# A change to a kernel

A Trainium2 kernel in raw Bass. Each change is traced through the code before it is run; then its result is given, and at the end why.

## The inputs

From the reference program:

~~~python
D_MODEL = 1024
BATCH = 1
SEQ = 256
DEPTH = 1
D_MIX = D_MODEL
ATTN_HEADS = 8
HEAD_DIM = 64
D_ATTN = ATTN_HEADS * HEAD_DIM
CONV_GROUPS = 8
D_CONV = D_MIX - D_ATTN
CONV_WIDTH = 3
IDX_HEADS = 8
IDX_DIM = 64
MAX_TOPK = 256
Q_BLOCK = 128
PEER_HEADS = 8
PEER_KEYS = 128
PEER_EXPERTS = PEER_KEYS * PEER_KEYS
PEER_HALF = 128
PEER_QDIM = 2 * PEER_HALF
PEER_TOPK = 16
EPS = 1e-6
SPLITS = [D_ATTN, D_ATTN, D_ATTN, D_CONV, D_CONV, D_CONV, IDX_HEADS * IDX_DIM, IDX_DIM, IDX_HEADS]
D_IN = sum(SPLITS)
DEPTH_2 = 2
N_Q_HEADS = 8
N_KV_HEADS = 2
ATTN_WIDTH = N_Q_HEADS * HEAD_DIM
KV_WIDTH = N_KV_HEADS * HEAD_DIM
WINDOW = 128
ATTN_BLOCK = 128
GMLP_GROUPS = 4
GMLP_GROUP_DIM = 128
GMLP_WIDTH = GMLP_GROUPS * GMLP_GROUP_DIM
CHUNK = 128
SPLITS_2 = (ATTN_WIDTH, KV_WIDTH, KV_WIDTH, ATTN_WIDTH,
          GMLP_WIDTH, GMLP_WIDTH, GMLP_WIDTH, D_MODEL, D_MODEL)
IN_WIDTH = sum(SPLITS_2)
ALPHA = (2 * DEPTH_2) ** 0.25
BETA = (8 * DEPTH_2) ** -0.25
LN_EPS = 1e-5
def setup_inputs(seed=0):
    out = dict(first_inputs(seed))
    for name, value in second_inputs(seed + 1).items():
        if name != "x":
            out[name + "_2"] = value
    return out
def setup_inputs(seed=0):
    import zlib
    import numpy as np
    out = dict(_drawn_inputs(seed))
    spreads = {}
    factors = {'norm2_w': 3.552,
     'q_norm_w': 8.0,
     'k_norm_w': 8.0,
     'conv_b': 8.0,
     'attn_out_norm_w': 4.049,
     'conv_out_norm_w': 4.512,
     'b_in_2': 8.0,
     'attn_sinks_2': 58.396,
     'gmlp_ln_g_2': 64.0,
     'gmlp_ln_b_2': 64.0,
     'b_spatial_2': 29.177,
     'b_out_2': 3.041}
    for name, (base, spread) in spreads.items():
        noise = np.random.default_rng([zlib.crc32(name.encode()), seed]).standard_normal(out[name].shape)
        drawn = base * np.exp(spread * noise) if base else spread * noise
        out[name] = __import__('jax').numpy.asarray(drawn.astype(out[name].dtype))
    for name, factor in factors.items():
        out[name] = (out[name] * factor).astype(out[name].dtype)
    return out
~~~

## The kernel

This version passes the check below. Parts that the changes do not touch are left out, as marked.

~~~python
from collections import namedtuple
from contextlib import ExitStack
import concourse.bass as bass
from concourse import mybir
ALU = mybir.AluOpType
ACT = mybir.ActivationFunctionType
AX = mybir.AxisListType.X
F32 = mybir.dt.float32
F32R = mybir.dt.float32r
I32 = mybir.dt.int32
U32 = mybir.dt.uint32
P = 128
# ... lines 13 to 15 left out
KC = D // P
# ... lines 17 to 34 left out
PAIRS = SLOTS - LOW_SLOTS
AHEAD = 2
EXPERTS = 4
N1W, N2W, B_ADA, CONV_W, CONV_B, ATT_W, CNV_W, Q_W, K_W, COLS = 0, 8, 16, 64, 76, 80, 84, 88, 89, 90
BQ, BK, BV, BUG, BZG, BZA, LCOLS = 0, 4, 5, 6, 10, 14, 18
GROUP_ROW = 512
def halves(name, n=512, chunks=KC, width=256):
    return [(name, at, min(width, n - at), chunks) for at in range(0, n, width)]
UNITS_1 = halves("iq") + [("idx", 0, 136, KC)]
for name in ("q", "k", "v", "cc", "cx", "cb"):
    UNITS_1 += halves(name)
UNITS_1 += halves("out", D)
MIX_UNITS = len(UNITS_1)
def queries_of(h):
    return ("wq", h * 2 * KEYS, 2 * KEYS, KC)
def keys_of(h):
    return ("sub", h * 2 * KEYS, 4 * KEYS, 1)
for h in range(0, EXPERT_HEADS, 2):
    UNITS_1 += [queries_of(h)] + ([queries_of(1)] if h == 0 else []) + [keys_of(h)] + ([queries_of(h + 1)] if h else [])
def columns_of(name, n):
    return [("columns", name, at, 0) for at in range(0, n, 2 * P)]
def rows_of(name, n, chunks):
    return [("rows", name, at, k) for at in range(0, n, 512) for k in range(0, chunks, 4)]
UNITS_2 = rows_of("vg", 512, KC) + columns_of("q", 512) + columns_of("kv", 2 * P) + columns_of("ug", 512) + columns_of("zg", 512) + \
    columns_of("za", 512) + rows_of("ga", D, KC) + rows_of("gg", D, KC) + rows_of("ba", D, HC) + rows_of("bg", D, HC) + rows_of("out", D, KC)
N1, N2 = len(UNITS_1), len(UNITS_2)
Piece = namedtuple("Piece", "unit column chunks place")
def pieces(units):
    out, place = [], 0
    for n, (name, at, width, chunks) in enumerate(units, BATCH):
        for j in range(width // P):
            out.append(Piece(n, j * P, chunks, place))
# ... lines 67 to 73 stand in the diff
assert len(LO_1) == len(PIECES_1)
def ada_column(n):
    return n if n >= 2 * KC else n // 2 + (KC if n % 2 == 0 else 0)
def raw_turn(n):
    return n - (n > OWN_UNIT)
def raw_unit(turn):
    return turn + (turn >= OWN_UNIT)
def starts(units):
    at = [0]
    for _, _, width, chunks in units:
        at.append(at[-1] + width * chunks)
    return at
AT_1 = starts(UNITS_1)
GROUP = 4
Use = namedtuple("Use", "name pieces tile owner")
def uses_of_layer():
    out, piece = [], 0
    def columns(name, n, owner="a"):
        nonlocal piece
        for _ in range(n):
            out.append(Use(name, (piece, piece + 1), None, owner))
            piece += 2
    def rows(name, n, chunks):
        nonlocal piece
        for _ in range(n):
            out.extend(Use(name, tuple(range(piece, piece + chunks // 2)), t, "d") for t in range(NT))
            piece += chunks // 2
    rows("vg", 1, KC)
    columns("q", 2)
    columns("kv", 1)
    columns("ug", 1)
    out.append(Use("vt", (), None, "a"))
# ... lines 106 to 160 left out
        self.n += 1
        ins.then_inc(self.sem, 1)
    def wait(self, back=0):
        self.eng.wait_ge(self.sem, self.n - back)
    def link(self, ins):
        self.mark(ins)
        self.wait()
def build(nc, a, out):
    ctx = ExitStack()
    with ctx:
        def sb(name, shape, dt=F32):
            return ctx.enter_context(nc.sbuf_tensor(name, shape, dt))
        def sem(name):
            return ctx.enter_context(nc.semaphore(name))
        wring = sb("wring", [P, RING, WUNIT])
        with ExitStack() as rounded_parts:
            whi, wlo = [rounded_parts.enter_context(nc.sbuf_tensor(n, [P, PRING, WPIECE], F32R)) for n in ("whi", "wlo")]
            xh, xl, yh, yl = [rounded_parts.enter_context(nc.sbuf_tensor(n, [P, KC, T], F32R)) for n in ("xh", "xl", "yh", "yl")]
        low_pairs = sb("low_pairs", [P, LOW_SLOTS, 2 * D])
        SPARE_AT = 7936
        with ExitStack() as spare_stack:
            spare_stack.enter_context(nc.sbuf_tensor("to_spare", [P, SPARE_AT], F32))
            spare_parts = spare_stack.enter_context(nc.sbuf_tensor("spare_parts", [P, 4, WPIECE], F32R))
        rows = sb("rows", [P, PAIRS, 2 * D])
        xT = sb("xT", [P, KC, T])
        hT = sb("hT", [P, KC, T])
        work = sb("work", [P, 8192])
        wsT = sb("wsT", [P, LAYERS * 4, P])
        pq = sb("pq", [P, 2, 2, T])
        sink = sb("sink", [P, LAYERS, HEADS])
        cols = sb("cols", [P, COLS])
# ... lines 192 to 197 stand in the diff
        mean = sb("mean", [P, P])
        blk = sb("blk", [P, P])
        rstd = sb("rstd", [P, T])
        smax = sb("smax", [P, NT, HEADS])
        ssum = sb("ssum", [P, NT, HEADS])
        ssink = sb("ssink", [P, NT, HEADS])
        warm = sb("warm", [P, 1])
        qk_root_, inv_q, inv_k = sb("qk_root_", [P, 2, NT * HEADS]), sb("inv_q", [P, NT, HEADS]), sb("inv_k", [P, NT * HEADS])
        inv_k_T, qk_weight = sb("inv_k_T", [P, P]), sb("qk_weight", [P, 1])
        ystat = sb("ystat", [P, NT, 2])
        top8 = sb("top8", [P, NT, 8])
        bn = sb("bn", [P, NT, 6])
        mv = sb("mv", [P, NT, 2])
        bn2 = sb("bn2", [P, NT, 2, 6])
        mv2 = sb("mv2", [P, NT, 2])
        flat = rows[:, :, :].rearrange("p r d -> p (r d)")
        class Area:
            def __init__(self, ap, at=0):
                self.ap, self.at = ap, at
            def take(self, n):
                self.at += n
                assert self.at <= self.ap.shape[1]
                return self.ap[:, self.at - n:self.at]
        r1 = Area(flat)
        ada = r1.take(ADA_RING * D).rearrange("p (s d) -> p s d", s=ADA_RING)
        p_buf = [r1.take(HEADS * P), r1.take(HEADS * T)]
        pt_buf = [r1.take(HEADS * P), r1.take(HEADS * T)]
        cbc = r1.take(D)
        y_place = Area(low_pairs[:, 6:, :].rearrange("p s d -> p (s d)"))
        sq = y_place.take(KC * T).rearrange("p (c t) -> p c t", t=T)
        cc = y_place.take(HC * T).rearrange("p (c t) -> p c t", t=T)
# ... lines 229 to 260 left out
        expert = [w3.take(PICKS).bitcast(I32) for _ in range(EXPERTS)]
        negtop = w3.take(1)
        gate = [w3.take(PICKS) for _ in range(EXPERTS)]
        gate_sum = [w3.take(1) for _ in range(EXPERTS)]
        gate_inv = [w3.take(1) for _ in range(EXPERTS)]
        dots = [w3.take(PICKS) for _ in range(2)]
        act_dots = [w3.take(PICKS) for _ in range(2)]
        weight = [w3.take(PICKS) for _ in range(2)]
        assert w3.at <= 4096
        count16 = sb("count16", [P, PICKS], I32)
# ... lines 271 to 309 left out
        aux = ctx.enter_context(nc.psum_tensor("aux", [P, 6, 512], F32))
        peer_sum = [aux[:, 2 + 2 * t:4 + 2 * t, :].rearrange("p b n -> p (b n)") for t in range(NT)]
        h2_tok = [pj[:, :, :].rearrange("p b n -> p (b n)"), aux[:, 0:2, :].rearrange("p b n -> p (b n)")]
        x_loaded, c_loaded, cols_loaded, par_loaded = sem("x_loaded"), sem("c_loaded"), sem("cols_loaded"), sem("par_loaded")
        w_loaded, own_unit_loaded = [sem(f"w_loaded{s}") for s in range(RING)], sem("own_unit_loaded")
        ada_loaded = [sem(f"ada_loaded{s}") for s in range(ADA_RING)]
        ada_used = sem("ada_used")
        last_ada_loaded, last_ada_used = sem("last_ada_loaded"), sem("last_ada_used")
        pool_chain, dve_chain, act_chain = sem("pool_chain"), sem("dve_chain"), sem("act_chain")
        const_ready = sem("const_ready")
# ... lines 320 to 322 left out
        mod_ready = sem("mod_ready")
# ... lines 324 to 378 left out
        def chunk_out(m, width=T):
            b, j, _, _ = SEATS_1[m]
# ... lines 381 to 384 left out
        def done(units, token_major):
            n, out = 0, []
            for name, at, width, _ in units:
# ... lines 388 to 398 left out
        def bank_free(pe, m):
            b, j, first, _ = SEATS_1[m]
# ... lines 401 to 511 left out
        def _(sp):
            sp.dma_start(xT[:, :, :], a["xT"].rearrange("c p t -> p c t")).then_inc(x_loaded, 16)
            def load_ada(n):
                if n >= ADA_RING:
                    sp.wait_ge(ada_used, n - ADA_RING + 1)
# ... lines 517 to 580 left out
                        was, q = divmod(unit - RING - N1, N2)
                        wait_lo(sp, was, 2 * q)
                        wait_lo(sp, was, 2 * q + 1)
                    s = raw_turn(unit) % RING
                    sp.dma_start(wring[:, s, :], a["w2"][l, n]).then_inc(w_loaded[s], 16)
            for t in range(NT):
                for c in range(2):
                    sp.wait_ge(x_normed, (LAYERS - 1) * 2 * NT + 2 * t + c + 1)
                    sp.dma_start(out[tile_of(t), half(c)], res[:, t, half(c)]).then_inc(stored, 16)
            sp.wait_ge(stored, 16 * 2 * NT)
        @block.gpsimd
        def _(pool):
            chain = Chain(pool, pool_chain)
            pool.memset(eps[:, 0:1], RMS_EPS).then_inc(const_ready, 1)
            pool.memset(eps[:, 1:2], LN_EPS).then_inc(const_ready, 1)
            pool.memset(ones[:, :], 1.0).then_inc(const_ready, 1)
            pool.memset(mean[:, :], 1.0 / D).then_inc(const_ready, 1)
            chain.link(pool.memset(ident[:, :], 0.0))
            pool.affine_select(out=ident[:, :], in_=ident[:, :], compare_op=ALU.not_equal, fill=1.0, base=0,
                               pattern=[[-1, P]], channel_multiplier=1).then_inc(const_ready, 1)
            chain.link(pool.memset(blk[:, :], 1.0))
            pool.affine_select(out=blk[:, 0:DH], in_=blk[:, 0:DH], compare_op=ALU.is_ge, fill=0.0, base=DH - 1,
                               pattern=[[0, DH]], channel_multiplier=-1).then_inc(const_ready, 1)
            pool.affine_select(out=blk[:, DH:], in_=blk[:, DH:], compare_op=ALU.is_ge, fill=0.0, base=-DH,
                               pattern=[[0, DH]], channel_multiplier=1).then_inc(const_ready, 1)
            pool.iota(count16[:, :], pattern=[[1, PICKS]], base=0, channel_multiplier=0).then_inc(const_ready, 1)
            pool.memset(u[:, :, 0:2], 0.0).then_inc(const_ready, 1)
            chain.link(pool.memset(spread, 0.0))
            pool.affine_select(out=spread.rearrange("p (c s d) -> p c s d", s=2, d=DH), in_=spread.rearrange("p (c s d) -> p c s d", s=2, d=DH),
                               compare_op=ALU.not_equal, fill=1.0, base=0, pattern=[[2, NT * HC], [1, 2], [0, DH]],
                               channel_multiplier=-1).then_inc(const_ready, 1)
            for t in range(NT):
# ... lines 613 to 624 stand in the diff
            pool.affine_select(out=wsT[:, :, :], in_=wsT[:, :, :], compare_op=ALU.is_ge, fill=0.0, base=0,
                               pattern=[[0, LAYERS * 4], [1, P]], channel_multiplier=-1).then_inc(const_ready, 1)
            base = 4 + 2 + 4 + 4 + NT
            for c in range(HC):
                pool.wait_ge(taken_act, base + 4 + c + 1)
                pool.tensor_tensor(u[:, c, 2:], u[:, c, 2:], cc[:, c, :], ALU.mult).then_inc(u_ready, 1)
            for g in range(NT * EXPERT_HEADS):
                pool.wait_ge(routed, g + 1)
                for j in range(PICKS):
                    n = g * PICKS + j
                    if n == LAST_ADA_SLOT:
                        pool.wait_ge(last_ada_used, KC)
                    if n >= SLOTS:
                        pool.wait_ge(pair_used, n - SLOTS + 1)
                    pool.indirect_dma_start(
                        out=pair(n), out_offset=None, in_=a["peer_uv"],
                        in_offset=bass.IndirectOffsetOnAxis(ap=expert[g % EXPERTS][:, j:j + 1], axis=0)) \
                        .then_inc(pair_loaded[n % SLOTS], 16)
            pool.iota(distance, pattern=[[-1, T]], base=P, channel_multiplier=1).then_inc(bias_iota, 1)
            pool.wait_ge(bias_lin, HEADS)
            chain.link(pool.affine_select(out=bias8[:, :, :], in_=bias8[:, :, :], compare_op=ALU.is_ge, fill=MASKED,
                                          base=P, pattern=[[0, HEADS], [-1, T]], channel_multiplier=1))
            pool.affine_select(out=bias8[:, :, :], in_=bias8[:, :, :], compare_op=ALU.is_ge, fill=MASKED,
                               base=-1, pattern=[[0, HEADS], [1, T]], channel_multiplier=-1).then_inc(bias_ready, 1)
            for l in range(1, LAYERS):
                pool.wait_ge(late_rows_loaded, 16 * (l + 1))
                pool.wait_ge(x_normed, l * 2 * NT)
                for t in range(NT):
                    pool.wait_ge(x_turned, (l - 1) * 2 * NT + 2 * t + 2)
                    chain.link(pool.tensor_scalar(res[:, t, :], res[:, t, :], ALPHA, None, ALU.mult))
                    pool.tensor_tensor(res[:, t, :], res[:, t, :], out_row, ALU.add).then_inc(residual, 1)
        @block.scalar
        def _(act):
            chain = Chain(act, act_chain)
            act.dma_start(cbc, a["c"].partition_broadcast(P).rearrange("p o d -> p (o d)")).then_inc(c_loaded, 16)
# ... lines 660 to 667 stand in the diff
            act.wait_ge(sums, 1)
            nc.scalar.activation(rstd[:, :], aux[:, 0, 0:T], ACT.Sqrt, bias=eps[:, 0:1], scale=1.0 / D).then_inc(std_ready, 1)
            rounded = [0]
            def round_to(n):
                for k in range(rounded[0], n):
# ... lines 673 to 680 stand in the diff
            round_to(2)
            act.dma_start(wsT[:, :, :], a["wsT"].rearrange("g s t -> s g t")).then_inc(par_loaded, 16)
            act.dma_start(sink[:, :, :].rearrange("p l h -> p (l h)"),
                          a["sink"].partition_broadcast(P).rearrange("p o d -> p (o d)")).then_inc(par_loaded, 16)
            act.dma_start(lcol[:, :, :], a["lcol"]).then_inc(par_loaded, 16)
            taken = [0]
            def take(dst, width=T, sq_to=None):
                m = taken[0]
                taken[0] += 1
                chunk_wait(act, m)
                if sq_to is not None:
                    nc.scalar.activation(sq_to, chunk_out(m, width), ACT.Square).then_inc(qk_sq, 1)
                nc.scalar.copy(dst, chunk_out(m, width)).then_inc(taken_act, 1)
            for c in range(4):
                take(iqT[:, c, :])
            take(ikT)
            take(iw[:, :, :].rearrange("p n h -> p (n h)"), width=NT * HEADS)
            round_to(3)
            for b in range(6):
                act.wait_ge(idx_raw, b + 1)
                dst = relu[0][:, b * 512:(b + 1) * 512] if b < 2 else relu[1][:, (b - 2) * 512:(b - 1) * 512]
                nc.scalar.activation(dst, aux[:, b, :], ACT.Relu).then_inc(idx_relu, 1)
            round_to(4)
            for c in range(4):
                take(qn[:, c, :], sq_to=sq[:, c, :])
                if c % 2:
                    round_to(c + 5)
            for c in range(4):
                take(kn[:, c, :], sq_to=sq[:, 4 + c, :])
                if c % 2:
                    round_to(c + 9)
            def qk_root(n):
                act.wait_ge(qk_sum, n + 1)
                nc.scalar.activation(qk_root_[:, n, :], aux[:, n, 0:NT * HEADS], ACT.Sqrt, bias=eps[:, 0:1], scale=1.0 / DH).then_inc(qk_std, 1)
# ... lines 715 to 726 left out
            def exps(s, buf, t, l=None, scale=None):
                act.wait_ge(s["negmax"], at(l, NT, t + 1))
                for h in range(HEADS):
                    nc.scalar.activation(probs(buf, t, h), probs(buf, t, h), ACT.Exp, bias=smax[:, t, h:h + 1],
# ... lines 731 to 754 left out
            for t in range(NT):
                act.wait_ge(att1["y_sq"], t + 1)
                nc.scalar.activation(ystat[:, t, 1:2], ystat[:, t, 0:1], ACT.Sqrt, bias=eps[:, 0:1], scale=1.0 / 512) \
                    .then_inc(att1["y_std"], 1)
            act.wait_ge(conv_sum, 1)
            nc.scalar.activation(rstd[:, :], aux[:, 4, 0:T], ACT.Sqrt, bias=eps[:, 0:1], scale=1.0 / 512).then_inc(conv_std, 1)
            for t in range(NT):
                ts = slice(t * P, (t + 1) * P)
                act.wait_ge(att1["y_turned"], t + 1)
                for c in range(HC):
                    nc.scalar.activation(yaT[:, c, ts], aux[:, 2 + t, c * P:(c + 1) * P], ACT.Copy,
                                         scale=cols[:, ATT_W + c:ATT_W + c + 1]).then_inc(att1["y_done"], 1)
# ... lines 767 to 781 left out
            for t, ts in enumerate(halves_):
                act.wait_ge(sums, 2 + t)
                nc.scalar.activation(rstd[:, ts], aux[:, 2 + t, 0:P], ACT.Sqrt, bias=eps[:, 0:1], scale=1.0 / D).then_inc(std_ready, 1)
            def shift(t):
                for c in range(KC):
                    act.wait_ge(h_scaled, (1 + t) * KC + c + 1)
                    h = hT[:, c, halves_[t]]
                    nc.scalar.activation(h, h, ACT.Identity, bias=mod[:, 3 * KC + c:3 * KC + c + 1]).then_inc(h_ready, 1)
# ... lines 790 to 808 left out
            def gate_exps(g):
                act.wait_ge(routed, g + 1)
                nc.scalar.activation(gate[g % EXPERTS], top, ACT.Exp, bias=negtop, accum_out=gate_sum[g % EXPERTS]).then_inc(gate_exp, 1)
# ... lines 812 to 820 left out
            for g in range(NT * EXPERT_HEADS):
                for k, (first, size) in enumerate(groups_of(g)):
# ... lines 823 to 826 left out
                    for j in range(first, first + size):
                        if g:
                            act.wait_ge(pair_used, (g - 1) * PICKS + j + 1)
                        nc.scalar.activation(diag[:, j, :], ident[:, :], ACT.Copy, scale=weight[g % 2][:, j:j + 1]).then_inc(diag_ready, 1)
# ... lines 831 to 847 left out
            for l in range(LAYERS):
                def col(n):
                    return lcol[:, l, n:n + 1]
                def take_pair(u, dst, func, bias):
                    wait_filled(act, l, u)
                    nc.scalar.activation(dst[0], bank(u)[:, 0:T], func, bias=col(bias[0]))
                    nc.scalar.activation(dst[1], bank(u)[:, T:], func, bias=col(bias[1])).then_inc(emptied["a"], 1)
                def take_columns(name, i, dst, func, bias):
                    take_pair(use(name, i), [dst[:, 2 * i + j, :] for j in range(2)], func, [bias + 2 * i + j for j in range(2)])
# ... lines 857 to 870 left out
                take_columns("q", 0, qT, ACT.Identity, BQ)
                layer_hi(act, l, 8, 9)
                take_columns("q", 1, qT, ACT.Identity, BQ)
                layer_hi(act, l, 10, 11)
                take_pair(use("kv"), [kT, vT], ACT.Identity, [BK, BV])
# ... lines 876 to 896 left out
                for t in range(NT):
                    act.wait_ge(vn_stat, l * NT + (t + 1))
                    nc.scalar.activation(mv[:, t, 1:2], mv[:, t, 1:2], ACT.Sqrt, bias=eps[:, 1:2]).then_inc(vn_std, 1)
# ... lines 900 to 926 left out
                for t in range(NT):
                    act.wait_ge(ln_stat, l * NT + t + 1)
                    nc.scalar.activation(mv2[:, t, 1:2], mv2[:, t, 1:2], ACT.Sqrt, bias=eps[:, 1:2]).then_inc(ln_std, 1)
# ... lines 930 to 936 left out
        def _(pe):
            mm = nc.tensor.matmul
# ... lines 939 to 946 left out
            def by_parts(o, w, x, start=True, stop=True):
                mm(o, w[0], x[0], start=start, stop=False)
                mm(o, w[0], x[1], start=False, stop=False)
                return mm(o, w[1], x[0], start=False, stop=stop)
            def input_parts(ready, count):
                seen = set()
                def chunk_parts(k):
                    if k not in seen:
                        pe.wait_ge(ready, count(k))
                        seen.add(k)
                    return xh[:, k, :], xl[:, k, :]
                return chunk_parts
            def whole(x, n, between=None, done=1):
                for _ in range(n):
                    hi, lo = parts(next_pieces(1))
                    chunks = hi.shape[1]
                    m = chunk[0]
                    chunk[0] += 1
                    bank_free(pe, m)
                    for k in range(chunks):
                        ins = by_parts(chunk_out(m), (hi[:, k, :], lo[:, k, :]), x(k), k == 0, k == chunks - 1)
                        if between:
                            between(k)
                    ins.then_inc(proj, done)
            def token_major(x):
                m = chunk[0]
                chunk[0] += NT
                for half_ in range(2):
                    w = part_pairs(next_pieces(2))
                    for t in range(NT):
                        if half_ == 0:
                            bank_free(pe, m + t)
                        o = chunk_out(m + t, 512)[:, half_ * 256:half_ * 256 + 256]
                        for k in range(KC):
                            ins = by_parts(o.rearrange("p (s n) -> p s n", s=2), [z[:, tile_of(t)] for z in x(k)], w(k),
                                           k == 0, k == KC - 1)
                        if half_ == 1:
                            ins.then_inc(proj, 1)
            def keep_busy(n, b):
                pe.wait_ge(const_ready, 13)
# ... lines 987 to 992 stand in the diff
            ins.then_inc(sums, 1)
            h_in = input_parts(h_split, lambda k: k + 1)
            def warm_up(n):
                for _ in range(n):
                    mm(aux[:, 1, 0:T], ident[:, :], xT[:, 0, :], start=True, stop=True)
            def first_products(k, n):
                pe.wait_ge(h_ready, k + 1)
                w_wait(pe, n)
                w, m = w_slot(n), 2 * n
                for j in range(1 if n == 2 else 2):
                    ins = mm(chunk_out(m + j), w[:, k, j * P:(j + 1) * P], hT[:, k, :], start=(k == 0 and j == 0), stop=(k == KC - 1),
                             skip_group_check=True)
                    if k == KC - 1 and n < 2:
                        ins.then_inc(proj, 1)
                if n == 2:
                    for t in range(NT):
                        ins = mm(chunk_out(m + 1)[:, t * HEADS:(t + 1) * HEADS], hT[:, k, tile_of(t)], w[:, k, P:P + HEADS], start=False, stop=(k == KC - 1),
# ... lines 1010 to 1022 stand in the diff
                for n in range(BATCH):
                    first_products(k, n)
            chunk[0] = BATCH_PIECES + 1
            whole(h_in, 1)
            pe.wait_ge(taken_act, 6)
            for t in range(NT):
                for h in range(HEADS):
                    r = slice(64 * (h // 4), 64 * (h // 4) + 64)
                    ins = mm(logit_bank(t, h), iqT[r, h % 4, t * P:(t + 1) * P], ikT[r, 0:(t + 1) * P], start=True, stop=True)
                    if h % (4 >> t) == (4 >> t) - 1:
                        ins.then_inc(idx_raw, 1)
            whole(h_in, 3)
            whole(h_in, 4)
            def qk_sums(n):
                pe.wait_ge(qk_sq, 4 * n + 4)
                pe.wait_ge(idx_relu, n + 1)
                for t in range(NT):
                    for c in range(HC):
                        m = HEADS * t + 2 * c
                        ins = mm(aux[:, n, m:m + 2], sq[:, 4 * n + c, tile_of(t)], blk[:, ::DH], start=True, stop=True)
                ins.then_inc(qk_sum, 1)
            qk_sums(0)
            token_major(h_in)
            qk_sums(1)
            whole(h_in, 2)
            pe.wait_ge(qk_inv, 1)
            pe.wait_ge(idx_relu, 6)
            nc.tensor.transpose(aux[0:NT * HEADS, 2, 0:P], inv_k[:, :], ident[:, :]).then_inc(inv_k_turned, 1)
            whole(h_in, 1)
            pe.wait_ge(inv_k_out, 1)
            pe.wait_ge(const_ready, 12)
            for c in range(HC):
                for t in range(NT):
                    ins = mm(aux[:, 3 + c // 2, (c % 2) * T + t * P:(c % 2) * T + (t + 1) * P], spread[:, (t * HC + c) * P:(t * HC + c + 1) * P],
# ... lines 1057 to 1059 left out
            def logits(s, q, k, l=None):
                for t in range(NT):
                    for h in range(HEADS):
                        ins = mm(logit_bank(t, h), q(h, t), k(h, (t + 1) * P), start=True, stop=True)
                        if h % (4 >> t) == (4 >> t) - 1:
                            ins.then_inc(s["logits"], 1)
            def turn_p(s, buf, l=None):
                for t in range(NT):
                    pe.wait_ge(s["probs"], at(l, NT * HEADS, (t + 1) * HEADS))
                    for k in range(t + 1):
                        for h in range(HEADS):
                            b = 2 * t + 2 * k + h // 4
                            ins = nc.tensor.transpose(aux[:, b, (h % 4) * P:(h % 4 + 1) * P], probs(buf, t, h)[:, k * P:(k + 1) * P], ident[:, :])
                            if h % 4 == 3:
                                ins.then_inc(s["p_turned"], 1)
            def sum_v(s, buf, v, l=None):
                for t in range(NT):
                    pe.wait_ge(s["p_out"], at(l, 6, 2 if t == 0 else 6))
                    for h in range(HEADS):
                        for k in range(t + 1):
                            ins = mm(aux[:, t, h * DH:(h + 1) * DH], probs_T(buf, t, k)[:, h, :], v(h, k), start=(k == 0), stop=(k == t))
                    ins.then_inc(s["summed"], 1)
            def turn_y(s, y, l=None):
                for t in range(NT):
                    pe.wait_ge(s["y_ready"], at(l, NT, t + 1))
                    for c in range(HC):
                        ins = nc.tensor.transpose(aux[:, 2 + t, c * P:(c + 1) * P], y[:, t, c * P:(c + 1) * P], ident[:, :])
# ... lines 1087 to 1094 left out
            for c in range(HC):
                pe.wait_ge(conv_sq, c + 1)
                ins = mm(aux[:, 4, 0:T], ones[:, :], sq[:, c, :], start=(c == 0), stop=(c == HC - 1))
# ... lines 1098 to 1101 left out
            for c in range(0, KC + 2, 2):
                if c < KC:
                    whole(mixed_in, 2)
                for k in range(max(c - 2, 0), c):
                    for t in range(NT):
                        pe.wait_ge(squares, KC + k + 1 if k < KC - 1 else 2 * KC + t)
                        ins = mm(aux[:, 2 + t, 0:P], ones[:, :], sq[:, k, t * P:(t + 1) * P], start=(k == 0), stop=(k == KC - 1))
                        if k == KC - 1:
                            ins.then_inc(sums, 1)
            def turn_h2(t):
                for c in range(KC):
                    ins = nc.tensor.transpose(h2_tok[t][:, c * P:(c + 1) * P], hT[:, c, t * P:(t + 1) * P], ident[:, :])
                ins.then_inc(h2_turned, 1)
            def score_query(h):
# ... lines 1116 to 1119 left out
                for s in range(2):
                    if h:
                        pe.wait_ge(queries_out, 2 * h + s - 1)
                    for k in range(KC):
                        ins = mm(aux[:, 4 + s, ts], w[:, k, s * P:(s + 1) * P], hT[:, k, ts], start=(k == 0), stop=(k == KC - 1))
                    ins.then_inc(queries, 1)
            def score_keys(h):
# ... lines 1127 to 1132 left out
                for t in range(1 if h == 0 else 0, NT):
                    for s in range(2):
                        ins = mm(aux[:, h % 2, (2 * t + s) * KEYS:(2 * t + s + 1) * KEYS], pq[:, h % 2, s, t * P:(t + 1) * P],
                                 w[:, 0, (2 * (h % 2) + s) * KEYS:(2 * (h % 2) + s + 1) * KEYS], start=True, stop=True)
                ins.then_inc(expert_scores, 1)
            def sum_pair(t, n):
                pe.wait_ge(diag_ready, n + 1)
                for c in range(KC):
                    ins = mm(peer_sum[t][:, c * P:(c + 1) * P], pair(n)[:, D + c * P:D + (c + 1) * P], diag[:, n % PICKS, :],
                             start=(n % (EXPERT_HEADS * PICKS) == 0 and c % 4 == 0), stop=False, skip_group_check=True)
                ins.then_inc(pair_used, 1)
            def early_scores_of_head_0():
                w_wait(pe, UNITS_1.index(queries_of(0)))
                w = w_slot(UNITS_1.index(queries_of(0)))
                for s in range(2):
                    for k in range(KC):
                        if s == 0:
                            pe.wait_ge(h_ready, KC + k + 1)
                        ins = mm(aux[:, 4 + s, 0:P], w[:, k, s * P:(s + 1) * P], hT[:, k, 0:P], start=(k == 0), stop=(k == KC - 1))
# ... lines 1152 to 1154 left out
                for s in range(2):
                    pe.wait_ge(early_query_out, s + 1)
                    ins = mm(aux[:, 0, s * KEYS:(s + 1) * KEYS], pq[:, 0, s, 0:P], w_slot(n)[:, 0, s * KEYS:(s + 1) * KEYS], start=True, stop=True)
# ... lines 1158 to 1162 left out
            def rows_pass(l, u, hi, lo, ready, at_=None, last_piece_behind=None):
                ts, last = tile_of(USES[u].tile), 2 * len(USES[u].pieces) - 1
                for i, p in enumerate(USES[u].pieces):
# ... lines 1166 to 1173 left out
                    for j in range(2):
# ... lines 1175 to 1177 left out
                        mm(bank(u), hi[:, k, ts], w_hi_[:, j, :], start=(k == 0), stop=False)
                        mm(bank(u), lo[:, k, ts], w_hi_[:, j, :], start=False, stop=False)
                        ins = mm(bank(u), hi[:, k, ts], w_lo_[:, j, :], start=False, stop=(k == last))
# ... lines 1181 to 1206 left out
            pe.wait_ge(const_ready, 13)
            for l in range(LAYERS):
# ... lines 1209 to 1228 left out
                def turn_quarter(src, t, c, b):
                    for q in range(4):
                        ins = nc.tensor.transpose(aux[:, b, q * P:(q + 1) * P], src[:, t, (4 * c + q) * P:(4 * c + q + 1) * P], ident[:, :])
# ... lines 1232 to 1246 left out
                if l == 0:
                    for t in range(NT):
                        for c in range(2):
                            for q in range(4):
                                ins = nc.tensor.transpose(aux[:, 2 * t + c, q * P:(q + 1) * P], xT[:, 4 * c + q, tile_of(t)], ident[:, :])
# ... lines 1252 to 1256 left out
                for t in range(NT):
                    ins = nc.tensor.transpose(bank(use("vt"))[:, tile_of(t)], vT[:, tile_of(t)], ident[:, :])
# ... lines 1259 to 1272 left out
                for t in range(NT):
                    pe.wait_ge(vn_ready, l * NT + (t + 1))
                    for g in range(4):
                        ins = mm(aux[:, 4 + t, g * P:(g + 1) * P], vg[:, t, g * P:(g + 1) * P], wsT[:, l * 4 + g, :], start=True, stop=True)
# ... lines 1277 to 1298 left out
        def _(dve):
            v = nc.vector
            chain = Chain(dve, dve_chain)
            def ada_dots(lo, hi):
                for n in range(lo, hi):
                    dve.wait_ge(ada_loaded[n % ADA_RING], 16 * (n // ADA_RING + 1))
                    tile = ada[:, n % ADA_RING, :]
                    v.tensor_tensor_reduce(tile, tile, cbc, 1.0, 0.0, ALU.mult, ALU.add,
                                           mod[:, ada_column(n):ada_column(n) + 1]).then_inc(ada_used, 1)
            def ada_bias(lo, hi):
                dve.wait_ge(ada_used, hi)
                chain.link(v.tensor_tensor(mod[:, lo:hi], mod[:, lo:hi], cols[:, B_ADA + lo:B_ADA + hi], ALU.add))
            def last_ada_tiles():
                dve.wait_ge(last_ada_loaded, 16)
                for c in range(KC):
                    tile = last_ada[:, c, :]
                    v.tensor_tensor_reduce(tile, tile, cbc, 1.0, 0.0, ALU.mult, ALU.add,
                                           mod[:, LAST_ADA + c:LAST_ADA + c + 1]).then_inc(last_ada_used, 1)
                dve.wait_ge(last_ada_used, KC)
                chain.link(v.tensor_tensor(mod[:, LAST_ADA:], mod[:, LAST_ADA:], cols[:, B_ADA + LAST_ADA:B_ADA + 6 * KC], ALU.add))
            def part(n):
                return mod[:, n * KC:(n + 1) * KC]
            def second_gain():
                chain.link(v.tensor_scalar(gain[:, :], part(4), 1.0, None, ALU.add))
                chain.link(v.tensor_tensor(gain[:, :], gain[:, :], cols[:, N2W:N2W + KC], ALU.mult))
            def second_norm():
                for t in range(NT):
                    ts = slice(t * P, (t + 1) * P)
                    dve.wait_ge(std_ready, 2 + t)
                    chain.link(v.reciprocal(rstd[:, ts], rstd[:, ts]))
                    for c in range(KC):
                        v.scalar_tensor_tensor(hT[:, c, ts], xT[:, c, ts], gain[:, c:c + 1], rstd[:, ts], ALU.mult, ALU.mult).then_inc(h_scaled, 1)
            dve.wait_ge(c_silu, 1)
            dve.wait_ge(cols_loaded, 16)
            lowered = [0]
            def low_to(n):
                for k in range(lowered[0], n):
                    split_lo(dve, "d", k)
                lowered[0] = n
            def h_low(c):
                dve.wait_ge(h_rounded, c + 1)
                v.tensor_tensor(xl[:, c, :], hT[:, c, :], full(xh[:, c, :]), ALU.subtract).then_inc(h_split, 1)
            dve.wait_ge(const_ready, 3)
            def first_dots(c):
                ada_dots(2 * c, 2 * c + 2)
            def scale_h(lo, hi):
                for c in range(lo, hi):
                    v.scalar_tensor_tensor(hT[:, c, :], xT[:, c, :], cols[:, N1W + c:N1W + c + 1], rstd[:, :], ALU.mult, ALU.mult).then_inc(h_scaled, 1)
            first_dots(0)
# ... lines 1348 to 1357 stand in the diff
            low_to(2)
            ada_dots(2 * KC, 2 * KC + ADA_RING)
            dve.wait_ge(taken_act, 6)
            dve.wait_ge(const_ready, 12)
            for h in range(HEADS):
                for t in range(NT):
                    dve.wait_ge(idx_relu, 2 * t + h // (4 >> t) + 1)
                    w, r = iw[:, t, head1(h):head1(h) + 1], probs(relu, t, h)
                    if h == 0:
                        chain.mark(v.tensor_scalar(score[t], r, w, None, ALU.mult))
                    else:
                        chain.wait(back=1)
                        chain.mark(v.scalar_tensor_tensor(score[t], r, w, score[t], ALU.mult, ALU.add))
            for t in range(NT):
                chain.wait(back=1)
                chain.mark(v.scalar_tensor_tensor(score[t], score[t], IDX_SCALE, keep[t], ALU.mult, ALU.add))
            for n in range(TOPK // 8):
                for t in range(NT):
                    chain.wait(back=1)
                    chain.mark(v.max(top8[:, t, :], score[t] if n == 0 else left[t]))
                for t in range(NT):
                    chain.wait(back=1)
                    chain.mark(v.match_replace(left[t], top8[:, t, :], score[t] if n == 0 else left[t], LOW))
            for t in range(NT):
                chain.wait(back=1)
                chain.mark(v.tensor_tensor(keep[t], score[t], left[t], ALU.is_gt))
            for t in range(NT):
                chain.wait(back=1 - t)
                v.tensor_scalar(keep[t], keep[t], 1.0, -MASKED, ALU.subtract, ALU.mult).then_inc(keep_ready, 1)
            def by_head(z):
                return z.rearrange("p (t c s) -> p t s c", c=HC, s=2)
            dve.wait_ge(qk_std, 2)
# ... lines 1390 to 1393 left out
            chain.mark(v.tensor_tensor(qk_weight[:, :], cols[:, Q_W:Q_W + 1], cols[:, K_W:K_W + 1], ALU.mult))
# ... lines 1395 to 1401 left out
            def mask_logits(s, buf, bias, t, l=None, scale=ATT_SCALE):
                for h in range(HEADS):
                    dve.wait_ge(s["logits"], at(l, 6, 2 * t + h // (4 >> t) + 1))
                    chain.mark(v.tensor_tensor_reduce(probs(buf, t, h), logit_bank(t, h), bias(t, h), scale, LOW,
                                                      ALU.add, ALU.max, smax[:, t, h:h + 1]))
# ... lines 1407 to 1422 left out
            for c in range(HC):
                dve.wait_ge(u_ready, c + 1)
                chain.mark(v.tensor_scalar(cc[:, c, :], u[:, c, 2:T + 2], cols[:, CONV_W + 2 * HC + c:CONV_W + 2 * HC + c + 1],
                                           cols[:, CONV_B + c:CONV_B + c + 1], ALU.mult, ALU.add))
            for tap in (1, 0):
                for c in range(HC):
                    chain.wait(back=HC - 1)
                    chain.mark(v.scalar_tensor_tensor(cc[:, c, :], u[:, c, tap:T + tap], cols[:, CONV_W + tap * HC + c:CONV_W + tap * HC + c + 1],
                                                      cc[:, c, :], ALU.mult, ALU.add))
# ... lines 1432 to 1437 left out
            for t in range(NT):
                dve.wait_ge(att1["probs"], (t + 1) * HEADS)
                chain.link(over_sums(att1, ytok, t))
                v.tensor_tensor_reduce(p_buf[t][:, 0:512], ytok[:, t, :], ytok[:, t, :], 1.0, 0.0, ALU.mult, ALU.add,
# ... lines 1442 to 1450 left out
            for c in range(HC):
                v.scalar_tensor_tensor(cc[:, c, :], cc[:, c, :], cols[:, CNV_W + c:CNV_W + c + 1], rstd[:, :], ALU.mult, ALU.mult) \
# ... lines 1453 to 1462 left out
            for c in range(KC):
# ... lines 1464 to 1467 left out
                if c < KC - 1:
                    v.scalar_tensor_tensor(xT[:, c, :], chunk_out(m), mod[:, 2 * KC + c:2 * KC + c + 1], xT[:, c, :], ALU.mult, ALU.add) \
# ... lines 1470 to 1476 left out
                else:
                    for t in range(NT):
                        ts = slice(t * P, (t + 1) * P)
                        v.scalar_tensor_tensor(xT[:, c, ts], chunk_out(m)[:, ts], mod[:, 2 * KC + c:2 * KC + c + 1], xT[:, c, ts], ALU.mult, ALU.add) \
# ... lines 1481 to 1506 left out
            def route_pairs(g):
                chain.link(v.tensor_tensor(combo.rearrange("p (k n) -> p k n", n=PICKS),
                                           half_top[:, 0, :].unsqueeze(2).broadcast_to([P, PICKS, PICKS]),
                                           half_top[:, 1, :].unsqueeze(1).broadcast_to([P, PICKS, PICKS]), ALU.add))
# ... lines 1511 to 1514 left out
            def route_experts(g):
# ... lines 1516 to 1521 left out
                chain.link(v.tensor_reduce(flat2(picked), rows_, AX, ALU.add))
                if g >= EXPERTS:
                    dve.wait_ge(pair_used, (g - EXPERTS + 1) * PICKS)
                v.scalar_tensor_tensor(expert[g % EXPERTS], picked[:, 0, :], float(KEYS), picked[:, 1, :], ALU.mult, ALU.add).then_inc(routed, 1)
# ... lines 1526 to 1529 left out
            def dot(g, j):
# ... lines 1531 to 1533 left out
                v.tensor_tensor_reduce(row, row, h2_tok[g // EXPERT_HEADS], 1.0, 0.0, ALU.mult, ALU.add,
# ... lines 1535 to 1544 left out
            def join(t):
                for c in range(KC):
                    x = xT[:, c, t * P:(t + 1) * P]
                    v.scalar_tensor_tensor(x, peer_sum[t][:, c * P:(c + 1) * P], mod[:, 5 * KC + c:5 * KC + c + 1], x, ALU.mult, ALU.add) \
# ... lines 1549 to 1589 left out
            for l in range(LAYERS):
                def vg_add(t):
                    wait_filled(dve, l, use("vg", t))
                    dve.wait_ge(vg_rows_loaded, 16)
                    v.tensor_tensor(vg[:, t, :], bank(use("vg", t)), vg_rows[:, l, :], ALU.add).then_inc(emptied["d"], 1)
                def gate_add(name, c, t):
# ... lines 1596 to 1598 left out
                    v.tensor_tensor(z[:, t, half(c)], bank(u), row[:, half(c)], ALU.add).then_inc(emptied["d"], 1)
# ... lines 1600 to 1605 left out
                def merge(c, t):
                    branch("bg", c, t)
                    wait_emptied(dve, l, use("bg", 2 * c + t))
                    v.tensor_tensor(sga[:, t, half(c)], sga[:, t, half(c)], sgg[:, t, half(c)], ALU.add).then_inc(gated, 1)
# ... lines 1610 to 1612 left out
                def add_out(c, t):
# ... lines 1614 to 1620 left out
                    v.tensor_tensor(z, bank(u), z, ALU.add).then_inc(emptied["d"], 1)
                    wait_emptied(dve, l, u)
                    chain.mark(v.bn_stats(bn2[:, t, c, :], z))
                def layer_norm(t):
# ... lines 1625 to 1629 left out
                    for c in range(2):
# ... lines 1631 to 1633 left out
                        v.scalar_tensor_tensor(z, z, mv2[:, t, 1:2], norm_rows[:, D + c * 512:D + (c + 1) * 512], ALU.mult, ALU.add).then_inc(x_normed, 1)
# ... lines 1635 to 1650 left out
                if l == 0:
                    dve.wait_ge(late_rows_loaded, 16)
                    for t in range(NT):
                        for c in range(2):
                            dve.wait_ge(x0_turned, 2 * t + c + 1)
                            v.scalar_tensor_tensor(res[:, t, half(c)], aux[:, 2 * t + c, :], ALPHA, out_row[:, half(c)], ALU.mult, ALU.add) \
# ... lines 1657 to 1659 left out
                for t in range(NT):
# ... lines 1661 to 1665 left out
                    v.tensor_tensor(ssink[:, t, :], smax[:, t, :], sk, ALU.add).then_inc(att2["sink_in"], 1)
# ... lines 1667 to 1669 left out
                for j in range(2):
                    ins = v.tensor_scalar(ug[:, 2 + j, :], bank(use("ug", 1))[:, j * T:(j + 1) * T], lcol[:, l, BUG + 2 + j:BUG + 3 + j], None, ALU.add)
# ... lines 1672 to 1674 left out
                for t in range(NT):
# ... lines 1676 to 1679 left out
                    v.scalar_tensor_tensor(z, z, mv[:, t, 1:2], lnv_b, ALU.mult, ALU.add).then_inc(vn_ready, 1)
                for t in range(NT):
                    dve.wait_ge(att2["sink_exp"], l * NT + (t + 1))
                    chain.link(v.tensor_tensor(ssum[:, t, :], ssum[:, t, :], ssink[:, t, :], ALU.add))
# ... lines 1684 to 1697 left out
                for t in range(NT):
                    dve.wait_ge(mixed, l * NT + (t + 1))
                    chain.mark(v.tensor_tensor(zg[:, :, tile_of(t)], by_chunk(aux[:, 4 + t, :]), by_chunk(brow[:, l, :]), ALU.add))
# ... lines 1701 to 1747 left out
def kernel(**inputs):
# ... lines 1749 to 1777 left out
    arrays = {
# ... lines 1779 to 1786 left out
        "cols": np.concatenate([col(x["norm1_w"]), col(x["norm2_w"]), col(x["b_ada"]), col(x["conv_w"].reshape(-1)), col(x["conv_b"]),
# ... lines 1788 to 1810 left out
~~~

## The check

Each version is built for the chip and then run in the instruction-level simulator with its race detector on. The run must end, and the outputs must be finite and agree with the reference within bounds. A version can fail by a data race, a semaphore race, a deadlock, NaN or inf, wrong values, a read of memory that it has not written, or a refusal by the build. The simulator fills memory that was never written with NaN and refuses most reads of bytes that still belong to an earlier tile.

## Change 1, to the kernel above

~~~diff
--- before.py
+++ after.py
@@ -67,7 +67,7 @@
             place += 1
     return out
 BATCH, BATCH_PIECES, OWN_UNIT = 3, 5, 4
-WARM = (5, 2, 2)
+WARM = (12, 5, 2, 2)
 ADA_AFTER = {4: range(16, 21), 7: (21, 22), 8: (23, 24), 9: (25, ), 13: range(26, 29), 18: range(29, 40)}
 PIECES_1 = pieces(UNITS_1[BATCH:MIX_UNITS])
 LO_1 = "d" * 2 + "p" * 14 + "d" * 16
@@ -192,6 +192,7 @@
         lcol = sb("lcol", [P, LAYERS, LCOLS])
         mod = sb("mod", [P, 48])
         gain = sb("gain", [P, KC])
+        scale_bias = sb("scale_bias", [P, KC])
         eps = sb("eps", [P, 2])
         ident = sb("ident", [P, P])
         ones = sb("ones", [P, P])
@@ -613,12 +614,6 @@
                 chain.link(pool.memset(keep[t], 0.0))
                 pool.affine_select(out=keep[t], in_=keep[t], compare_op=ALU.is_ge, fill=LOW, base=t * P,
                                    pattern=[[-1, (t + 1) * P]], channel_multiplier=1).then_inc(const_ready, 1)
-            pool.wait_ge(cols_loaded, 16)
-            for c in range(KC):
-                pool.wait_ge(ada_used, 2 * c + 2)
-                pool.tensor_scalar(gain[:, c:c + 1], mod[:, KC + c:KC + c + 1], cols[:, B_ADA + KC + c:B_ADA + KC + c + 1], 1.0,
-                                   ALU.add, ALU.add).then_inc(mod_ready, 1)
-                pool.tensor_tensor(mod[:, c:c + 1], mod[:, c:c + 1], cols[:, B_ADA + c:B_ADA + c + 1], ALU.add).then_inc(mod_ready, 1)
             for n in range(2, LO_1.rindex("p") + 1):
                 split_lo(pool, "p", n)
             pool.wait_ge(par_loaded, 48)
@@ -660,8 +655,11 @@
             act.dma_start(cols[:, :], a["cols"]).then_inc(cols_loaded, 16)
             act.wait_ge(c_loaded, 16)
             nc.scalar.activation(cbc, cbc, ACT.Silu).then_inc(c_silu, 1)
-            act.wait_ge(const_ready, 2)
+            act.wait_ge(const_ready, 3)
+            act.wait_ge(cols_loaded, 16)
+            nc.scalar.activation(scale_bias[:, :], cols[:, B_ADA + KC:B_ADA + 2 * KC], ACT.Identity, bias=ones[:, 0:1]).then_inc(mod_ready, 1)
             nc.scalar.activation(warm[:, :], eps[:, 0:1], ACT.Sqrt)
+            act.wait_ge(mod_ready, 1)
             act.wait_ge(x_loaded, 16)
             for c in range(KC):
                 nc.scalar.activation(sq[:, c, :], xT[:, c, :], ACT.Square).then_inc(squares, 1)
@@ -673,8 +671,11 @@
                     split_hi(act, k)
                 rounded[0] = n
             for c in range(KC):
+                act.wait_ge(ada_used, 2 * c + 2)
+                nc.scalar.activation(gain[:, c:c + 1], mod[:, KC + c:KC + c + 1], ACT.Identity, bias=scale_bias[:, c:c + 1]).then_inc(mod_ready, 1)
+                nc.scalar.activation(mod[:, c:c + 1], mod[:, c:c + 1], ACT.Identity, bias=cols[:, B_ADA + c:B_ADA + c + 1]).then_inc(mod_ready, 1)
                 act.wait_ge(h_scaled, c + 1)
-                act.wait_ge(mod_ready, 2 * c + 2)
+                act.wait_ge(mod_ready, 2 * c + 3)
                 nc.scalar.activation(hT[:, c, :], hT[:, c, :], ACT.Identity, bias=mod[:, c:c + 1], scale=gain[:, c:c + 1]).then_inc(h_ready, 1)
                 act.wait_ge(h_ready, c + 1)
                 nc.scalar.copy(xh[:, c, :], hT[:, c, :]).then_inc(h_rounded, 1)
@@ -987,6 +988,8 @@
                 for _ in range(n):
                     mm(aux[:, b, 0:2 * P], ident[:, :], wsT[:, 0:2, :].rearrange("p g t -> p (g t)"), start=True, stop=True)
             pe.wait_ge(const_ready, 7)
+            for _ in range(WARM[0]):
+                mm(aux[:, 1, 0:P], ident[:, :], blk[:, :], start=True, stop=True)
             for c in range(KC):
                 pe.wait_ge(squares, c + 1)
                 ins = mm(aux[:, 0, 0:T], ones[:, :], sq[:, c, :], start=(c == 0), stop=(c == KC - 1))
@@ -1010,13 +1013,13 @@
                                  skip_group_check=True)
                     if k == KC - 1:
                         ins.then_inc(proj, 2)
-            warm_up(WARM[0])
+            warm_up(WARM[1])
             first_products(0, 0)
             first_products(0, 1)
-            warm_up(WARM[1])
+            warm_up(WARM[2])
             first_products(1, 0)
             first_products(1, 1)
-            warm_up(WARM[2])
+            warm_up(WARM[3])
             first_products(0, 2)
             first_products(1, 2)
             for k in range(2, KC):
@@ -1348,10 +1351,12 @@
             dve.wait_ge(std_ready, 1)
             chain.link(v.reciprocal(rstd[:, :], rstd[:, :]))
             dve.wait_ge(x_loaded, 16)
-            scale_h(0, 4)
+            scale_h(0, 2)
             first_dots(1)
-            scale_h(4, KC)
-            for c in range(2, KC):
+            scale_h(2, 5)
+            first_dots(2)
+            scale_h(5, KC)
+            for c in range(3, KC):
                 first_dots(c)
             for c in range(KC):
                 h_low(c)
~~~

### Trace

1. The hunks in order.
 - `WARM` grows from three entries to four.
 - `scale_bias` is a new SBUF tensor [128, 8] fp32, 32 bytes a partition.
 - Pool loses its waits on `cols_loaded` and `ada_used`, and the 16 instructions that finished `gain` and `mod[:, 0:8]` and incremented `mod_ready`.
 - ScalarE now waits `const_ready` 3 and `cols_loaded` 16, writes `scale_bias` (`mod_ready` +1), and waits `mod_ready` 1.
 - The ScalarE chunk loop now computes `gain[:, c]` and `mod[:, c]`; its wait becomes `2 * c + 3`.
 - TensorE gains 12 matmuls from `ident` and `blk` into `aux` bank 1, and the `warm_up` indices move by one.
 - VectorE interleaves `scale_h` and `first_dots` differently.

2. `WARM` indices. The new 12 is used by the inserted loop. `WARM[1]`, `[2]`, `[3]` are 5, 2, 2, the former `[0]`, `[1]`, `[2]`. All three printed users were renumbered, so no index leaves the tuple.

3. Is `scale_bias` written before it is read? The writer is `activation(scale_bias, cols[:, B_ADA + KC:B_ADA + 2 * KC], Identity, bias=ones[:, 0:1])`. Its input is columns 24 to 31 of `cols`, whose DMA is issued just above by the same queue and awaited with `cols_loaded` 16. Its bias is `ones`. Pool increments `const_ready` for `eps` 0, `eps` 1, then `ones`, giving 1, 2, 3; the wait was raised from 2 to 3. The warm-up Sqrt reads `eps[:, 0:1]`, covered by the same value. A [P,1] fp32 SBUF operand is a legal bias, and the result is b + 1. The reader comes after `act.wait_ge(mod_ready, 1)`, which only that write can satisfy first, since Pool's increments are gone.

4. Semaphore arithmetic of `mod_ready`. After the first write it is 1. Trip c adds two: c=0 ends at 3, c=3 at 9, c=7 at 17. The waits are 2c+3: 3, 9, 17. Each is met exactly when both writes of that trip have completed. All printed increments come from ScalarE, which the Trainium skill describes as strict FIFO, so no other increment can stand in. Any other waiter in the omitted lines cannot be checked; a threshold up to 16 would still be reached.

5. Are the dot products in `mod` complete when ScalarE reads them? `ada_column(n)` sends even n to n//2 + 8 and odd n to n//2. For c=0, n=0 gives column 8 and n=1 column 0. For c=3, n=6 gives 11 and n=7 gives 3. For c=7, n=14 gives 15 and n=15 gives 7. `act.wait_ge(ada_used, 2 * c + 2)` therefore covers exactly both columns, as VectorE increments `ada_used` once per dot in queue order. The gain becomes mod + (b + 1), formerly mod + b + 1: equal but for rounding. The shift is mod + b, in place on one column, with `cols` already loaded.

6. Could the final activation read stale `gain` or `mod`? It takes both as operands after the wait on 2c+3, so the same-engine read after write has its semaphore. The `gain` and `mod` writes use different columns and need no order between them.

7. Does a later writer of `gain` collide? `second_gain` on VectorE overwrites all of it. Before that, `h_low(c)` waits `h_rounded` c+1 for c up to 7. ScalarE increments `h_rounded` after waiting `h_ready` c+1, which follows the activation that read `gain`. After `h_rounded` 8 every read and write of `gain` on ScalarE is done. The later `ada_bias` call sites are omitted; the printed dots that follow start at column 16.

8. What went with Pool's removed waits? After its constants Pool goes to `split_lo(pool, "p", n)` from n=2, whose body is omitted. By its name and split it needs the rounded high part, and ScalarE rounds pieces 2 and up from `round_to(3)` on, after the whole chunk loop, which itself waits `ada_used` 16. Nothing printed later on Pool reads `cols`, `gain` or `mod`. The `const_ready` numbers do not change, since the removed block never incremented it.

9. TensorE's 12 matmuls. They follow `pe.wait_ge(const_ready, 7)`. Counting: `eps` 1, 2, `ones` 3, `mean` 4, `ident` 5, the two halves of `blk` 6 and 7. Both operands are finished. Shapes are 128 by 128 fp32, 128 columns, 512 bytes of one bank. Does bank 1 hold anything? The squares accumulate in bank 0, with its own `start`, and the zero region is per bank, so the accumulation there is untouched. ScalarE reads only bank 0 for the first `rstd`. The existing `warm_up` writes bank 1 shortly afterwards from the same engine, and MATMULs complete in program order. Bank 1's first printed readers are after `idx_raw`, whose matmuls use `start=True`. No collision appears.

10. VectorE's new order and deadlock. `scale_h(0, 2)`, `(2, 5)`, `(5, 8)` cover every chunk once; the dots run 0, 1, 2, then 3 to 7, still n = 0 to 15 ascending. ScalarE at c=0 needs `ada_used` 2, produced before VectorE waits `std_ready`, and `h_scaled` 1. At c=1 it needs `ada_used` 4 from `first_dots(1)`, at c=7 `ada_used` 16 and `h_scaled` 8. VectorE meets no wait on this loop until `h_low`. `std_ready` is incremented by ScalarE ahead of the loop, once `sums` arrives from TensorE, which needs only constants and `squares`. The ring loads wait for dots in the same ascending order, so they still free in turn. The added ScalarE waits early on depend on Pool's first three memsets and on a DMA already issued; `c_silu` precedes them. No cycle forms.

11. Space. Growth is 32 bytes a partition; `RING`, `PRING` and the slot counts are in omitted lines, so the total cannot be formed. The overlays (`rounded_parts`, `rows`) are allocated ahead of `scale_bias`, so their mutual positions stay the same.

12. Weighing. The riskiest new accesses are ScalarE's reads of `mod` and its rewritten `gain`; `act.wait_ge(ada_used, 2 * c + 2)` and the `2 * c + 3` wait close them. What remains is an unseen waiter on `mod_ready` or a tight SBUF total, neither of which the printed lines support. The forecast is that the version passes.

Verdict before the run: it passes the check (chance of passing: 90 in 100).

### Result

The version passed the check. It also gave the right result on a Trainium2 chip.

## Why change 1 passed

A near version failed with a data race:

~~~text
RaceCondition: Single-core race (core 0)
READ(cols) without proper synchronization with prior op WRITE(cols) that updates cols_loaded to 16, but this READ only waited on cols_loaded >= 0. The prior op is SDMA packets on HWDGE queue of Activation (qActDynamicHW) engines 0,1,2,3,4,5,6,7,8,9,10,11,12,13,14,15 (#1 on engine 0).
Prior Instruction I-1489 : ACT DMACopy out=[dt.float32@cols_set:[[90, 128], [1, 90]]] in=[dt.float32@in_cols_set:[[90, 128], [1, 90]]] queue=qActDynamicHW mode=Copy oob_is_err=True cce_op=AluOpType.bypass single_packet=False ant_dge_precooked=True  update:S[cols_loaded]+=16
[cut]
~~~

From that version to this one:

~~~diff
--- before.py
+++ after.py
@@ -657,4 +657,5 @@
             nc.scalar.activation(cbc, cbc, ACT.Silu).then_inc(c_silu, 1)
             act.wait_ge(const_ready, 3)
+            act.wait_ge(cols_loaded, 16)
             nc.scalar.activation(scale_bias[:, :], cols[:, B_ADA + KC:B_ADA + 2 * KC], ACT.Identity, bias=ones[:, 0:1]).then_inc(mod_ready, 1)
             nc.scalar.activation(warm[:, :], eps[:, 0:1], ACT.Sqrt)
~~~

The easiest break is in ScalarE's new work. Its first new instruction computes `scale_bias` from `cols[:, B_ADA + KC:B_ADA + 2 * KC]`, and `cols` arrives by `act.dma_start(cols[:, :], a["cols"]).then_inc(cols_loaded, 16)` from the same queue. Issuing a DMA from ScalarE does not make ScalarE wait for its data. The line that closes this is `act.wait_ge(cols_loaded, 16)`, printed just before the activation.

The near version lacks only that line. Its message names the pair's writer, the `cols` DMACopy on the Activation queue, and says the read "only waited on cols_loaded >= 0". The reader's instruction is cut; it is likely the `scale_bias` activation, the first printed ScalarE read of `cols` after the DMA. The removed Pool block carried its own `pool.wait_ge(cols_loaded, 16)`, so moving the arithmetic to ScalarE required the wait to move too.

The rule comes from the DMA page of the Trainium skill: only the full 16 on the completion semaphore means the data has landed. The message applies it.

The other moved inputs are also held: `act.wait_ge(ada_used, 2 * c + 2)` covers columns `c` and `KC + c` of `mod`, and `2 * c + 3` counts the one `scale_bias` increment plus two per trip.

The trace in hindsight. Step 3 decided it: it tied the `cols` read to "awaited with `cols_loaded` 16", the very line whose absence raced in the near version. Steps 4 to 6 recount correctly: `mod_ready` reaches 3, 9 and 17 for c = 0, 3 and 7, and `ada_used` 2, 8 and 16 cover the matching columns. 

Step 8 rested partly on a guess about the omitted `split_lo` body, step 4 left unseen `mod_ready` waiters open, and steps 11 and 12 left the SBUF total open. The pass settles those doubts for the checker, and the chip run gave the right result.

To carry over. When arithmetic moves to another engine, list the waits that stood with it and check that the new engine waits for each input's DMA to complete, even when that engine issued the DMA itself.
